# A change to a kernel

A Trainium2 kernel in Tile. Each change is traced through the code before it is run; then its result is given, and at the end why.

## The inputs

From the reference program:

~~~python
D_MODEL = 1024
BATCH = 1
SEQ = 512
DEPTH = 1
HG_WIDTH = D_MODEL // 2
HG_HEAD_DIM = 128
HG_HEADS = HG_WIDTH // HG_HEAD_DIM
ML_WIDTH = D_MODEL - HG_WIDTH
ML_V_DIM = 128
ML_HEADS = ML_WIDTH // ML_V_DIM
ML_QK_DIM = ML_V_DIM // 2
D_MIX = HG_WIDTH + ML_WIDTH
CONV_WIDTH = 4
D_FF = 2816
CHUNK = 64
EPS = 1e-6
SPLIT_SIZES = (HG_WIDTH, HG_WIDTH, HG_WIDTH, HG_WIDTH,
               ML_HEADS * ML_QK_DIM, ML_HEADS * ML_QK_DIM,
               ML_WIDTH, ML_WIDTH,
               ML_HEADS, ML_HEADS)
D_IN = 4 * HG_WIDTH + 2 * ML_HEADS * ML_QK_DIM + 2 * ML_WIDTH + 2 * ML_HEADS
kernel_name = "hymba_hgrn2_mlstm_macaron_sandwich"
_drawn_inputs = setup_inputs
def setup_inputs(seed: int = 0) -> dict:
    key = jax.random.key(seed)
    ks = jax.random.split(key, 16)
    nrm = jax.random.normal
    gate_bias = jnp.concatenate([
        0.1 * nrm(ks[8], (DEPTH, ML_HEADS)),
        jnp.linspace(3.0, 6.0, ML_HEADS)[None, :] + 0.1 * nrm(ks[9], (DEPTH, ML_HEADS))], axis=-1)
    return {
        "x": nrm(ks[0], (BATCH, SEQ, D_MODEL), jnp.float32),
        "norm_pre": 1.0 + 0.05 * nrm(ks[1], (DEPTH, 3, D_MODEL)),
        "norm_post": 1.0 + 0.05 * nrm(ks[2], (DEPTH, 3, D_MODEL)),
        "ffn1_w_in": nrm(ks[3], (DEPTH, D_MODEL, 2 * D_FF)) * D_MODEL ** -0.5,
        "ffn1_w_out": nrm(ks[4], (DEPTH, D_FF, D_MODEL)) * D_FF ** -0.5,
        "w_mix_in": nrm(ks[5], (DEPTH, D_MODEL, D_IN)) * D_MODEL ** -0.5,
        "conv_w": nrm(ks[6], (DEPTH, CONV_WIDTH, 2 * ML_HEADS * ML_QK_DIM)) * CONV_WIDTH ** -0.5,
        "conv_b": 0.02 * nrm(ks[7], (DEPTH, 2 * ML_HEADS * ML_QK_DIM)),
        "mlstm_gate_bias": gate_bias,
        "hgrn_lb_logits": 0.5 * nrm(ks[10], (DEPTH + 1, HG_WIDTH)),
        "hgrn_norm": 1.0 + 0.05 * nrm(ks[11], (DEPTH, HG_WIDTH)),
        "mlstm_norm": 1.0 + 0.05 * nrm(ks[12], (DEPTH, ML_WIDTH)),
        "w_mix_out": nrm(ks[13], (DEPTH, D_MIX, D_MODEL)) * D_MIX ** -0.5,
        "ffn2_w_in": nrm(ks[14], (DEPTH, D_MODEL, 2 * D_FF)) * D_MODEL ** -0.5,
        "ffn2_w_out": nrm(ks[15], (DEPTH, D_FF, D_MODEL)) * D_FF ** -0.5,
    }
def setup_inputs(seed=0):
    import zlib
    import numpy as np
    out = dict(_drawn_inputs(seed))
    spreads = {}
    factors = {'conv_b': 4.876}
    for name, (base, spread) in spreads.items():
        noise = np.random.default_rng([zlib.crc32(name.encode()), seed]).standard_normal(out[name].shape)
        drawn = base * np.exp(spread * noise) if base else spread * noise
        out[name] = __import__('jax').numpy.asarray(drawn.astype(out[name].dtype))
    for name, factor in factors.items():
        out[name] = (out[name] * factor).astype(out[name].dtype)
    return out
~~~

## The kernel

This version passes the check below. Parts that the changes do not touch are left out, as marked.

~~~python
from collections import deque
from contextlib import ExitStack, contextmanager
import concourse.bass as bass
import concourse.tile as tile
from concourse import mybir
from concourse.masks import make_identity
F32 = mybir.dt.float32
F32R = mybir.dt.float32r
AF = mybir.ActivationFunctionType
ALU = mybir.AluOpType
PSUM = bass.MemoryType.PSUM
P = 128
T = 512
D = 1024
FF = 2816
NT = T // P
ND = D // P
NF = FF // P
EPS = 1e-6
RAW, WBUF, PAD, LATE, NEXT, FRONT, STEP = 3, 4, 128, 112, 64, 96, 16
PAIRS = NF // 2
HALF = T // 2
KH = ND // 2
QUARTER = 256
FILL = (6, 5, 2, 2)
NH = 4
W = 512
# ... lines 28 to 33 left out
HEADS = [("c1", 0), ("c3", 0), ("c2", 0), ("c4", 0), ("p1", 1), ("e1", 0), ("e3", 0)]
HEADS += [("e2", 0), ("p1", 2), ("p2", 1), ("e4", 0), ("p2", 2)]
ORDER = HEADS + [("p5", 1), ("p5", 2), ("p6", 1), ("p6", 2), ("p3", 1), ("p7", 1), ("p3", 2), ("p4", 1), ("p7", 2)]
for _t in range(HEAD, PAIRS):
    if _t == FILLED:
        ORDER += [("p1", _t), ("p5", _t), ("p4", _t - 1), ("p2", _t), ("p6", _t), ("p1", _t + 1), ("p3", _t), ("p7", _t)]
    else:
        ORDER += [("p1", _t)] * (_t != FILLED + 1) + [("p5", _t), ("p4", _t - 1)] + [(p, _t) for p in ("p6", "p2", "p3", "p7")]
# ... lines 42 to 48 left out
SUMS = {0: (("p1", 0), ("p2", 0)), 1: (("p1", 1), ("p6", 0))}
for _r in range(2, PAIRS):
    _s, _t, _n = SEQ[_r - 1], SEQ[_r], [t for t in SEQ[_r + 1 : _r + 2] if t not in ONCE]
    SUMS[_t] = (("p3", _s) if _t in ONCE else ("p1", _t)), ("p4", _s)
# ... lines 53 to 55 left out
    else:
        ORDER2 += [("p6", _t)] + ([("p1", t) for t in _n] if _t in ONCE else [("p2", _t)])
    ORDER2 += [("p3", _t)] + [("p1", t) for t in _n if _t not in ONCE] + [("p7", _t)]
# ... lines 59 to 66 left out
LAST, APART, TWICE = {"f1": 4, "f2": 2}, (5, 7, 9), (5, 9)
# ... lines 68 to 72 left out
LIES = {"any": (0, -16, -80, 48), "mix": (-16, 0, -80, 48), "out": (-80, 48, 0, -16)}
class Load:
    def __init__(self, key, src, a, b, ring="raw", depth=3, ahead=3, group=None):
        self.key, self.src, self.a, self.b, self.ring, self.depth, self.ahead = key, src, a, b, ring, depth, ahead
        self.group = group
class Item:
    def __init__(self, key, loads, rows=None, adds=(), dst=None, sums=False):
        self.key, self.loads, self.rows, self.adds, self.dst, self.sums = key, loads, rows, adds, dst, sums
        self.reads = {key, *(k for pair in adds for k in pair)}
class Layer:
    def __init__(self, ctx, tc, aps):
        self.tc, self.nc = tc, tc.nc
        self.__dict__.update(aps)
        nc = self.nc
        pool = lambda name, **kw: ctx.enter_context(tc.tile_pool(name=name, bufs=1, **kw))
        self.cp, self.wp, self.sp, self.psp = pool("cp"), pool("wp"), pool("sp"), pool("psp", space=PSUM)
        self.uid, self.hold = 0, ()
        self.wt, self.free, self.slot = None, deque(), {}
        self.ident = self.cp.tile([P, P], F32, name="ident")
        make_identity(nc, self.ident)
        self.nhalf = self.cp.tile([P, 8], F32, name="nhalf")
        nc.gpsimd.memset(self.nhalf, -0.5)
        self.xs = self.cp.tile([P, NT, D], F32, name="xs")
        xq = {n: self.cp.tile([P, 2 * D + 2 * STEP * (n == 0)], F32R, name=f"xq{n}") for n in (1, 2, 3, 0)}
        self.xt = [xq[n] for n in range(4)]
        self.xq = [t[:, : 2 * D].rearrange("p (b k t) -> p b k t", b=2, k=KH) for t in self.xt]
        x0 = self.xt[0].rearrange("p (b x) -> p b x", b=2)[:, :, :D].rearrange("p b (k t) -> p b k t", k=KH)
        self.xh = [x0, *self.xq[1:]]
        self.prm = self.cp.tile([P, 36], F32, name="prm")
        self.dram = dram = ctx.enter_context(tc.tile_pool(name="sums", bufs=1, space=bass.MemoryType.DRAM))
        self.sums_of = {
            (f, h, k2): dram.tile([P, 4, QUARTER], F32, name=f"{f}sums{h}_{k2}")
            for f in ("f1", "f2") for h in range(2) for k2 in OUT[f][h] if k2 in QUARTERED[f][h]
        }
    def nm(self, s):
        self.uid += 1
        return f"{s}_{self.uid}"
    def ps(self):
        return self.psp.tile([P, 512], F32, tag="ps", bufs=8, name=self.nm("ps"))
    def col(self, n=1):
        return self.sp.tile([P, n], F32, tag=f"col{n}", bufs={1: 12}.get(n, 4), name=self.nm("col"))
    def gain(self, tag, row):
        g = self.cp.tile([P, D], F32, tag=tag, bufs=1, name=self.nm(tag))
        self.nc.sync.dma_start(g, row.broadcast_to([P, D]))
# ... lines 117 to 122 left out
        self.row = self.hf[:, 14:16, :].rearrange("p a t -> p (a t)")
# ... lines 124 to 126 left out
    def gain_row(self, row, h):
        v = slice(512 * h, 512 * h + 512)
# ... lines 129 to 135 left out
    def spin(self, n, x):
        for _ in range(n):
            self.nc.tensor.matmul(self.spare[:, :P], x, x, start=True, stop=True)
    def mm3(self, ps, sh, sl, mh, ml, start, stop, **kw):
        mm = self.nc.tensor.matmul
        mm(ps, sh, mh, start=start, stop=False, **kw)
        mm(ps, sh, ml, start=False, stop=False, **kw)
        mm(ps, sl, mh, start=False, stop=stop, **kw)
    def xop(self, k, part, t0, t1):
        q = self.xq[2 * (t0 // HALF) + k // KH]
        return q[:, part, k % KH, t0 % HALF : (t1 - 1) % HALF + 1]
    def weights(self, items):
# ... lines 148 to 150 left out
        for n, it in enumerate(self.items):
# ... lines 152 to 159 left out
        for ld in order:
            ring = rings.setdefault(ld.ring, [])
            before = ring[-ld.depth] if len(ring) >= ld.depth else None
            at = -1 if before is None else users[before.key][-1]
            ats[ld] = max(at, users[ld.key][0] - ld.ahead, ats[ring[-1]] if ring else -1)
            ring.append(ld)
            if ld.group is not None:
                latest[ld.group] = max(latest.get(ld.group, -1), at)
# ... lines 168 to 171 left out
    def load_due(self, n):
        lds = self.due.pop(n, ())
        for ld in lds:
            pool = self.wp if ld.ring == "raw" else self.hpool
# ... lines 176 to 186 left out
    def load(self, ld):
        self.loaded = self.nc.sync.dma_start(self.raw[ld.key], ld.src)
        if ld.key[:2] == ("f1", "out"):
            self.loaded1 = self.loaded
    def lie(self, kind):
        used = [o for _, o, _ in self.slot.values()]
        at = LIES[kind]
        first = 1 + (kind == "out")
        tries = [(n, d) for n in self.free for d in (at[:first] if n < 2 else at[first - 1 :: -1])]
        for n, d in tries + [(n, d) for d in at[first:] for n in self.free]:
            o = FRONT + 2 * D * n + d
            if o + 2 * D <= self.wt.shape[1] and all(abs(o - a) >= 2 * D for a in used):
                return n, o
    def split(self):
# ... lines 201 to 203 left out
        _, a, b = raw.shape
        if it.dst:
            w = it.dst()
        else:
            if self.wt is None:
                self.wt = self.wp.tile([P, 2 * D * WBUF + FRONT + PAD], F32R, name="w")
# ... lines 210 to 213 left out
            w = self.wt[:, o : o + 2 * D].rearrange("p (b k t) -> p b k t", b=2, k=a)
            self.slot[id(w)] = n, o, w
        hi, lo = self.both(w)
        if it.sums:
            raw, hi, lo = (self.flat(v)[:, QUARTER:] for v in (raw, hi, lo))
        self.ready.append((w, it.dst is not None))
        rows = it.rows
        if rows is None:
            nc.scalar.copy(hi, raw)
            yield
            self.low = nc.vector.tensor_tensor(lo, raw, hi.bitcast(F32), op=ALU.subtract)
        else:
            for j in range(a):
                nc.scalar.activation(hi[:, j], raw[:, j], AF.Copy, scale=rows[:, j : j + 1])
            yield
            for j in range(a):
                nc.vector.scalar_tensor_tensor(
                    lo[:, j], raw[:, j], rows[:, j : j + 1], hi[:, j].bitcast(F32), op0=ALU.mult, op1=ALU.subtract
                )
        with self.behind(*self.hold):
            for out, other in it.adds:
                o, c = self.raw[out], self.raw[other]
                late = out[1] >= (HEAD if out[0] == "f1" else 1)
                added = (nc.vector if late else nc.gpsimd).tensor_tensor(o, o, c, op=ALU.add)
# ... lines 238 to 241 left out
        yield
# ... lines 243 to 249 left out
    def place(self, t, o):
        return t[:, o : o + 2 * D].rearrange("p (b k t) -> p b k t", b=2, k=KH)
    def feed(self, most=WBUF):
        while self.items and self.alive + sum(not own for _, own in self.ready) < most:
            for _ in self.split():
# ... lines 255 to 264 left out
            self.free.append(self.slot.pop(id(w))[0])
    def rpow(self, ss, a, b):
        nc = self.nc
        n = ss.shape[1]
        m, r = self.col(n), self.col(n)
        nc.gpsimd.tensor_scalar(m, ss, a, b, op0=ALU.mult, op1=ALU.add)
        nc.gpsimd.tensor_tensor(r, m, self.nhalf[:, :n], op=ALU.pow)
        return r
    def turn(self, src, h):
        pt = self.ps()
        for c in range(4):
# ... lines 276 to 290 stand in the diff
        self.nc.scalar.copy(dst[:, 0], pv)
        yield
        self.nc.vector.tensor_tensor(dst[:, 1], pv, dst[:, 0].bitcast(F32), op=ALU.subtract)
        yield
        self.nc.scalar.copy(self.xf[h][:, :, v], pv)
        yield
    def sums(self, i, src):
        nc = self.nc
        v = slice((i % 2) * P, (i % 2 + 1) * P)
        f = [x[:, :, v] for x in self.xf]
# ... lines 301 to 307 stand in the diff
        if not self.second:
            hi(a21, p0)
        hi(two, p1)
        nc.scalar.copy(a22, p1)
        if not self.second:
            lo(a21, p0)
        self.lowed = lo(two, p1)
        yield
        sub(p1, p0, a22)
        sub(p0, p0, f[0])
        hi(s3, p0)
        lo(s3, p0)
        yield
        sub(p0, f[0], p1)
        hi(s1, p1)
        lo(s1, p1)
        yield
        hi(s2, p0)
        sub(p1, f[1], p0)
        lo(s2, p0)
        yield
        hi(s4, p1)
        lo(s4, p1)
# ... lines 331 to 338 stand in the diff
        else:
            self.gs.append(self.sums(i, src))
            next(self.gs[-1])
    def junk(self):
        return self.sp.tile([P, 512], F32, tag="junk", bufs=1, name=self.nm("junk"))
    def rms(self, parts, scale=1.0, n=2):
        nc = self.nc
        s2 = 1.0 / (scale * scale)
        b = s2 * EPS
        for h in range(n):
            ss, m = self.col(), self.col()
            out = self.junk()[:, : parts[h].shape[1]]
            self.square = nc.scalar.activation(out, parts[h], AF.Square, accum_out=ss)
            nc.gpsimd.tensor_scalar(m, ss, s2 / D, b, op0=ALU.mult, op1=ALU.add)
            b = m
            yield
        r = self.col()
        self.pow = nc.gpsimd.tensor_tensor(r, b, self.nhalf[:, :1], op=ALU.pow)
        yield r
    def pre(self, i, g, turned=False):
        r, xn = self.root(i, turned)
# ... lines 360 to 362 left out
    def root(self, i, turned=False):
        x = self.xs[:, i, :]
        parts = [x[:, :512], x[:, 512:]]
        *_, r = self.rms(parts[::-1] if turned else parts)
        if i % 2:
            xn = self.hf[:, 16:18, :].rearrange("p a t -> p (a t)")
        else:
            xn = self.sp.tile([P, D], F32, tag="xn", bufs=1, name=self.nm("xn"))
        return r, xn
    def scaled(self, i, g, r, xn, h):
        v = slice(512 * h, 512 * h + 512)
        scaled = self.nc.vector.scalar_tensor_tensor(xn[:, v], self.xs[:, i, v], r, g[:, v], op0=ALU.mult, op1=ALU.mult)
        self.normed = [self.square, scaled]
    def post0(self, pieces, g, scale):
        y, parts = self.st("y"), []
        rms = self.rms(parts, scale, 2 * len(pieces))
        for ps, v in pieces:
            parts.append(ps)
            next(rms)
            self.nc.vector.tensor_tensor(y[:, v], ps, g[:, v], op=ALU.mult)
        return y, parts, rms
    def post1(self, i, y, parts, rms, pieces, g, out=None):
        nc = self.nc
        for ps, v in pieces:
            parts.append(ps)
            next(rms)
            o = ps if out is None else out[:, v]
            nc.vector.tensor_tensor(o, ps, g[:, 512 + v.start : 512 + v.stop], op=ALU.mult)
        r = next(rms)
        late = (1, pieces[0][0] if out is None else out)
        turned, added = out is None and i == NT - 1, None
        for h, v in (late, (0, y)) if turned else ((0, y), late):
            x = self.xs[:, i, 512 * h : 512 * h + 512]
            with self.behind(*[added] * (turned and added is not None)):
                added = nc.vector.scalar_tensor_tensor(x, v, r, x, op0=ALU.mult, op1=ALU.add)
        self.added = [self.square, added]
    @contextmanager
    def behind(self, *instructions):
        with ExitStack() as stack:
            for i in instructions:
                stack.enter_context(self.tc.issue_after(i.ins))
            yield
    def last(self, mm, ys, pieces, g, after, trans, head, out=lambda i: ()):
# ... lines 406 to 414 left out
    def in_mm(self, ps, w, t0, t1):
        hs = [(t, t + HALF) for t in range(t0, t1, HALF)]
        for k in range(ND):
            self.in_k(ps, w, k, hs)
    def in_k(self, ps, w, k, hs):
        mm = self.nc.tensor.matmul
        for n, (a, b) in enumerate(((0, 0), (0, 1), (1, 0))):
            for m, (u0, u1) in enumerate(hs):
                mm(
                    ps[:, u0:u1], w[:, a, k, :], self.xop(k, b, u0, u1),
                    start=k + n + m == 0, stop=k == ND - 1 and n == 2, skip_group_check=True,
                )
    def head_pass(self, t, m):
        if t == len(self.head):
            self.head.append((self.pull(), self.ps()))
        (w, ps), (a, b) = self.head[t], ((0, 0), (0, 1), (1, 0))[m]
        for k in range(ND):
            self.nc.tensor.matmul(
                ps[:, :HALF], w[:, a, k, :], self.xop(k, b, 0, HALF), start=m + k == 0, stop=m == 2 and k == ND - 1
            )
    def head4(self, trans, scaled):
        self.head = []
        lows = [self.low]
        self.full_split()
        with self.behind(*lows, self.low):
            scaled(2, 0)
        with self.behind(self.added[0]):
            self.full_split()
            with self.behind(self.low):
# ... lines 444 to 453 left out
    def open_ffn(self, ctx, second=False):
# ... lines 455 to 458 left out
        self.xf = [self.hf[:, j : j + 2, :].rearrange("p a (b t) -> p (a b) t", t=HALF) for j in (NF - 4, NF - 2)]
        sq = [hp.tile([P, 2 * D + PAD], F32R, tag="s", bufs=3, name=self.nm("sq")) for _ in range(3)]
        self.sq = [self.both(self.place(t, LATE)) for t in sq]
        xq = [self.both(x) for x in self.xh]
        self.stay = [self.place(t, NEXT) for t in sq]
        self.left = {"p1": xq[0], "p2": xq[1], "p4": xq[3], "p5": xq[2], "p6": self.sq[0], "p7": self.sq[2], "p3": self.sq[1]}
        self.left.update({"c1": xq[0], "c2": xq[1], "c3": xq[0], "c4": xq[1]})
        self.left.update({"e1": xq[2], "e2": xq[3], "e3": xq[2], "e4": xq[3]})
        self.gs, self.held, self.copies = [], {}, []
        self.hs, self.bank, self.later, self.u, self.had = deque(), {}, deque(), {}, set()
    def prod(self, p, t, feed=True):
# ... lines 470 to 472 left out
        into = {"p2": "p1", "p4": "p5", "c2": "c1", "c4": "c3", "e2": "e1", "e4": "e3"}.get(p, p)
        if p == "p3" and t >= self.filled:
            into = "p6"
        ps = self.bank[into, t] = self.bank.get((into, t)) or self.ps()
# ... lines 477 to 494 left out
        had, bank, nc = self.had, self.bank, self.nc
# ... lines 496 to 545 left out
        for _ in range(4):
# ... lines 547 to 551 left out
        for _ in range(2):
# ... lines 553 to 680 left out
        for _ in self.split():
# ... lines 682 to 717 left out
        self.nc.vector.tensor_tensor(lo, src, hi.bitcast(F32), op=ALU.subtract)
    def h_tile(self, k2, dst=None):
        hi, lo = dst or self.s_place()
        src = self.hf[:, 2 * k2 : 2 * k2 + 2, :]
        self.two_parts(hi, lo, src)
        return hi, lo
    def h_quarters(self, k2, n=None):
        src = self.by_chunk(k2)
        once = lambda pool, tag, bufs, o: pool.tile([P, D], F32R, tag=tag, bufs=bufs, name=self.nm("once"))[:, o:]
        if n is not None:
            parts = self.x_place(n)
        else:
            places = [(self.wp, "raw", RAW, P - 2 * STEP), (self.cp, "gpre", 1, STEP // 2)]
            parts = [once(*places[k2 in APART and m]) for m in range(2)]
        parts = [v[:, : 3 * QUARTER].rearrange("p (k c t) -> p k c t", c=2, t=P) for v in parts]
# ... lines 733 to 748 left out
    def s_tile(self, f):
        parts = self.s_place()
        self.two_parts(*parts, f)
        parts = [t.rearrange("p k (c u t) -> p k u c t", u=2, t=P) for t in parts]
# ... lines 753 to 778 left out
    def ffn_out(self, gpost_row, scale, after, trans, head):
# ... lines 780 to 783 left out
        low = self.low
# ... lines 785 to 806 left out
        def plain(C, w, h, i, v, begin):
            hi, lo = ([t[:, kk * 512 : (kk + 1) * 512] if len(t.shape) == 2 else t[:, kk] for kk in range(2)] for t in h)
# ... lines 809 to 823 left out
        def quartered(C, M, a, s, begin, early):
# ... lines 825 to 831 left out
            v, at = self.pull(), (1, 0, 2, 3)
# ... lines 833 to 840 left out
        def common(M, t):
            p1, q, x, y = t
# ... lines 843 to 859 left out
        for half in range(2):
            C = [[self.ps() for _ in range(2)] for _ in range(2)]
            M, T, left = None, None, len(QF[half])
            for m, k2 in enumerate(OF[half][: PAIRS - LF * half]):
                more(n + 2)
                h, sums = made.popleft()
                if sums:
                    begin = M is None
                    if begin:
                        M = {p: self.ps() for p in ("p1", "p5", "p7", "p6")}
                    quartered(C, M, h, sums, begin, half and OF[1][m : m + 2] == list(TWICE)[::-1])
                    left -= 1
                    if left == 0:
                        T = common(M, [self.hf[:, j, :] for j in ROWS] if half else [self.st("c") for _ in range(4)])
# ... lines 874 to 916 left out
        for _ in range(n):
# ... lines 918 to 927 left out
        w, ps = self.pull(), self.ps()
# ... lines 929 to 938 left out
    def t_mm(self, ps, w, k, kk, i, turned=None):
        s = (i * P, (i + 1) * P)
        xh, xl = (turned[i // 2, k // KH][:, b, k % KH, :] if turned and i % 2 else self.xop(k, b, *s) for b in range(2))
# ... lines 942 to 964 left out
    def mix_items(self):
        w, wo = self.w_mix_in[0], self.w_mix_out[0]
        made = []
        def item(src, a, b, rows=None):
# ... lines 969 to 973 left out
        pair = lambda m, k2, c0: m[k2 * 2 * P : (k2 + 1) * 2 * P, c0 : c0 + 512].rearrange("(k p) d -> p k d", p=P)
# ... lines 975 to 982 left out
    def ffn_items(self, name, w_in, w_out):
# ... lines 984 to 999 left out
        def load(t, r, group=None, once=None):
# ... lines 1001 to 1004 left out
            src = w_in[k * 4 * P : (k + 1) * 4 * P, c0 : c0 + 2 * P].rearrange("(k p) f -> p k f", p=P)
            key = (name, t, r) if once is None else (name, t, r, once)
            return Load(key, src, KH, 2 * P, *ring, 8, group)
        if second:
# ... lines 1009 to 1012 left out
            for n, (p, t) in enumerate(ORDER2):
                key = (name, t, place[p]) + ((once.index((p, t)),) if (p, t) in once else ())
                dst = (lambda n=2 * (n == 0): self.stay[n]) if n < 2 else None
                made.append(Item(key, own.get((p, t), ()), None, adds.get((p, t), ()), dst))
        else:
            own = {("p1", t): [load(t, r) for r in "abdc"] for t in range(2, PAIRS)}
            own["c1", 0] = [load(t, r, None if (t, r) == (0, "d") else name) for t in range(2) for r in "acbd"]
            stay = {"c1": 2, "c3": 0, "c4": 1}
            for p, t in ORDER:
                if p[0] == "e":
                    continue
                dst = (lambda n=stay[p]: self.stay[n]) if p in stay else None
                made.append(Item((name, t, place[p]), own.get((p, t), ()), None, adds.get((p, t), ()), dst))
        for h in range(2):
            for k2 in OUT[name][h]:
                src = w_out[k2 * 2 * P : (k2 + 1) * 2 * P, h * 512 : (h + 1) * 512].rearrange("(k p) d -> p k d", p=P)
                key = (name, "out", h, k2)
                four = k2 in QUARTERED[name][h]
                made.append(Item(key, [Load(key, src, 2, 512, "raw2", 5, 8)], sums=four))
                if four:
                    key, src = (*key, "sums"), self.sums_of[name, h, k2].rearrange("p (a j) f -> p a (j f)", a=2)
                    made.append(Item(key, [Load(key, src, 2, 512, "raw2", 5, 8)]))
# ... lines 1035 to 1037 left out
    def lower_bound(self):
        nc, mc = self.nc, self.cp
# ... lines 1040 to 1043 left out
        nc.vector.tensor_tensor(e0, l0, mx, op=ALU.subtract)
        nc.vector.tensor_tensor(e1, l1, mx, op=ALU.subtract)
# ... lines 1046 to 1053 left out
    def small_params(self):
        nc = self.nc
        mc = self.cp
# ... lines 1057 to 1071 left out
        self.one = mc.tile([P, 1], F32, name="one")
# ... lines 1073 to 1075 left out
    def masks(self, mc, mb):
# ... lines 1077 to 1079 left out
        for n, c in enumerate(LEVELS):
# ... lines 1081 to 1094 left out
    def forget_gates(self, mb):
# ... lines 1096 to 1108 left out
        for p, f in enumerate(fs):
# ... lines 1110 to 1119 left out
        for p, f in enumerate(fs):
            G = mb.tile([P, 2, T], F32, tag="G", bufs=2, name=self.nm("G"))
            for a in range(2):
                for c in range(NT):
                    s = slice(c * P, (c + 1) * P)
# ... lines 1125 to 1129 left out
    def hgrn_decays(self, p):
# ... lines 1131 to 1133 left out
        nc.vector.tensor_tensor(H, G, H, op=ALU.subtract)
# ... lines 1135 to 1140 left out
            G.rearrange("p a (c t) -> p a c t", c=NT)[:, :, 1:, :], AF.Exp,
        )
        d = self.sp.tile([P, 2, T], F32, tag="xn", bufs=1, name=self.nm("ek"))
        parity = lambda t: t.rearrange("p (n o) s -> p n o s", o=2)
        for odd, out in enumerate((parity(chunks(d))[:, :, 0], parity(chunks(d))[:, :, 1, ::-1])):
            e, h = (parity(t)[:, :, odd] for t in (end, chunks(H)))
            nc.vector.tensor_tensor(out, e.broadcast_to([P, 4, P]), h, op=ALU.subtract)
        nc.scalar.activation(d, d, AF.Exp)
        return d
    def hgrn_edges(self, p, d):
# ... lines 1151 to 1160 stand in the diff
        c = LEVELS[n]
        q, kk, G = self.q[p], self.kk[p], self.G[p]
        blk = lambda t: t.rearrange("p a t -> p (a t)").rearrange("p (b two c) -> p b two c", two=2, c=c)
        qe = self.st("qe")
        qe3 = qe.rearrange("p (b c) -> p b c", c=c)
        if c > 1:
            ref = blk(G)[:, :, 0, c - 1 : c].broadcast_to([P, 512 // c, c])
            nc.vector.tensor_tensor(qe3, blk(G)[:, :, 1, :], ref, op=ALU.subtract)
            el = self.st("el").rearrange("p (m s) -> p m s", s=P)
            for odd in range(2):
                halves = lambda t: t.rearrange("p m (b two c) -> p m b two c", two=2, c=c)[:, :, :, 0, :]
                chunk = lambda t: halves(t.rearrange("p a (c o s) -> p (a c) o s", o=2, s=P)[:, :, odd, :])
                g = chunk(G)
                nc.vector.tensor_tensor(
                    halves(el[:, :, ::-1] if odd else el), g[:, :, :, c - 1 : c].broadcast_to(g.shape), chunk(kk), op=ALU.subtract
# ... lines 1176 to 1180 left out
        yield
# ... lines 1182 to 1184 left out
        yield
# ... lines 1186 to 1188 left out
        else:
            for m in range(NT):
                v = slice(m * P, (m + 1) * P)
                nc.tensor.matmul(sc[:, v], ke[:, m, :], qe[:, v], start=True, stop=True)
        yield
        two = lambda t: t.rearrange("p m (x c) -> p m x c", c=c)
        so = self.sT[:, 8 * p : 8 * p + 8, :].rearrange("p (m o) t -> p m (o t)", o=2)
        so = so.rearrange("p m (x two c) -> p m x two c", two=2, c=c)[:, :, :, 1, :]
        mk = self.mask[:, n].rearrange("p o t -> p (o t)")[:, None, :].broadcast_to([P, NT, P])
        nc.vector.copy_predicated(so, two(mk), two(sc.rearrange("p (m t) -> p m t", m=NT)))
        yield
    def hgrn_levels(self, p, kes, per, then=lambda: None):
        L = [self.hgrn_level(p, n, kes[n % 2]) for n in range(len(LEVELS))]
        N = len(L)
        next(L[0])
        next(L[0])
        self.hgrn_diag(p)
        self.fill(per // 2)
        next(L[0])
        d = self.hgrn_decays(p)
        self.fill(per // 2)
        next(L[1])
        next(L[0])
        self.fill(per)
        for n in range(1, N, 2):
            if n > 1:
                next(L[n])
            next(L[n])
            next(L[n + 1])
            if n > 1:
                next(L[n - 2])
                next(L[n - 1])
            next(L[n + 1])
            self.fill(2 * per)
            next(L[n])
            next(L[n + 1])
# ... lines 1225 to 1227 left out
        next(L[N - 2])
        next(L[N - 1])
    def hgrn_diag(self, p):
        nc = self.nc
        kr = self.st("kr").rearrange("p (a n s) -> p a n s", a=2, n=2)
        nc.scalar.copy(kr, self.kk[p].rearrange("p a (n o s) -> p a n o s", o=2, s=P)[:, :, :, 1, ::-1])
        for a in range(2):
            sc = self.ps()
            for c in range(NT):
                s = slice(c * P, (c + 1) * P)
# ... lines 1238 to 1240 left out
            two = lambda t: t.rearrange("p (n o s) -> p n (o s)", o=2, s=P)
            nc.vector.copy_predicated(
                two(self.sT[:, 4 * h : 4 * h + 4, :].rearrange("p n s -> p (n s)")),
                self.eye.rearrange("p o s -> p (o s)")[:, None, :].broadcast_to([P, 2, 2 * P]), two(sc),
            )
    def hgrn_states(self):
        nc = self.nc
        banks = [self.ps() for _ in range(NT - 1)]
        for c, ps in enumerate(banks):
            for h in range(NH):
                nc.tensor.matmul(
                    ps[:, h * P : (h + 1) * P], self.kdt[:, h, c * P : (c + 1) * P], self.vh[:, c, h, :], start=True, stop=True
                )
        for c, ps in enumerate(banks):
# ... lines 1255 to 1263 left out
    def gate_weights(self, mc, mb):
        nc = self.nc
        raw = mb.tile([P, ND, 8], F32, name="graw")
        nc.sync.dma_start(raw, self.w_mix_in[0][:, MG : MG + 8].rearrange("(k p) f -> p k f", p=P))
        self.gw = mb.tile([P, ND, 100], F32R, name="gw")
        nc.gpsimd.memset(self.gw.bitcast(I32), 0)
        for g in range(2):
            hi, lo = (self.gw[:, :, c0 + 32 * g : c0 + 32 * g + 4] for c0 in (0, 64))
            r = raw[:, :, 4 * g : 4 * g + 4]
            nc.gpsimd.tensor_copy(hi, r)
            nc.gpsimd.tensor_tensor(lo, r, hi.bitcast(F32), op=ALU.subtract)
    def job_rows(self):
        ps = self.ps()[:100]
        self.make_sums()
        for k in range(ND):
            for n in range(2):
                for m in range(2):
                    v = slice(HALF * m, HALF * (m + 1))
                    self.nc.tensor.matmul(
                        ps[:, v], self.gw[:, k, :], self.xop(k, n, HALF * m, HALF * (m + 1)),
                        start=k + n + m == 0, stop=k == ND - 1 and n == 1, skip_group_check=True,
                    )
            if k % 2 == 1 and k < ND - 1:
                yield
        self.z = self.mb.tile([36, 2, T], F32, tag="tmp", bufs=1, name="z")
        self.nc.scalar.copy(self.z[:, 1], ps[64:100])
        self.nc.vector.scalar_tensor_tensor(self.z[:, 0], ps[0:36], self.gb, self.z[:, 1], op0=ALU.add, op1=ALU.add)
        self.got.add("rows")
        yield
    def gate_rows(self, mc):
# ... lines 1294 to 1302 left out
        nc.vector.scalar_tensor_tensor(lf, x, 0.0, lf, op0=ALU.min, op1=ALU.subtract)
        nc.vector.tensor_tensor_scan(B, self.one[32:36].broadcast_to([4, T]), lf, 0.0, op0=ALU.mult, op1=ALU.add)
        nc.vector.tensor_copy(b, B)
        nc.vector.tensor_tensor(i, i, b, op=ALU.subtract)
# ... lines 1307 to 1317 left out
        def by_tokens():
            self.aT = mc.tile([P, NT, NH], F32, name="aT")
            self.emT = mc.tile([P, NT, NH], F32, name="emT")
            for out, rows in ((self.aT, first), (self.emT, least)):
                for c in range(NT):
                    nc.sync.dma_start(out[:, c, :], rows[:, c * P : (c + 1) * P].rearrange("h p -> p h"))
        return by_tokens
    def spread_maxima(self):
        self.m = []
        for n, tag in enumerate(("gpre", "gpost")):
            m = self.cp.tile([P, 2, T], F32, tag=tag, bufs=1, name=self.nm("m"))
            self.nc.sync.dma_start(m, self.maxima[None, 2 * n : 2 * n + 2, :].broadcast_to([P, 2, T]))
            self.m += [m[:, a].rearrange("p (c t) -> p c t", c=NT) for a in range(2)]
    def conv(self, n, ps):
        nc = self.nc
        x = self.st("cx")
        nc.scalar.copy(x, ps)
        self.turned_x(n // 2, n % 2)
        tap = lambda j: self.prm[:, 4 * j + n : 4 * j + n + 1]
        y = self.qk[:, n, :]
# ... lines 1338 to 1341 left out
    def mlstm_head(self, h):
# ... lines 1343 to 1346 left out
        nc.vector.tensor_tensor(e4, self.aT[:, :, h : h + 1].broadcast_to([P, NT, P]), m, op=ALU.subtract)
        end = self.mend[:, h, :].rearrange("p (c o) -> p c o", o=1)
        nc.vector.tensor_copy(end, m[:, :, P - 1 : P])
        r = slice(64 * (h % 2), 64 * (h % 2) + 64)
        d = self.qdm[r, h // 2].rearrange("p (c t) -> p c t", c=3)
        nc.vector.tensor_tensor(d, end[r, :3].broadcast_to([64, 3, P]), m[r, 1:], op=ALU.subtract)
# ... lines 1353 to 1357 left out
        yield
        o = 64 * (h % 2)
        sc = self.ps()
        for c in range(NT):
            s = slice(c * P, (c + 1) * P)
            nc.tensor.matmul(sc[:, s], self.qk[o : o + 64, 2 + h // 2, s], self.qk[o : o + 64, h // 2, s], start=True, stop=True)
            yield
        nc.vector.scalar_tensor_tensor(self.pT[:, h, :], sc, 0.125, e, op0=ALU.mult, op1=ALU.mult)
        yield
    def mlstm_scores(self, mc):
# ... lines 1368 to 1373 left out
        next(H[0])
        next(H[1])
        for h in range(0, NH, 2):
            self.fill(3)
            for g in H[h + 2 : h + 4]:
                next(g)
            self.fill(3)
            for _ in range(NT + 1):
                next(H[h])
                next(H[h + 1])
        nc.vector.tensor_tensor(w, self.aT, self.mend.rearrange("p h c -> p c h"), op=ALU.subtract)
        nc.scalar.activation(w, w, AF.Exp)
        self.kw = mc.tile([P, 2, 3, P], F32, name="kw")
        self.C = mc.tile([P, 2, 3, 258], F32, name="C")
        nc.gpsimd.memset(self.C, 0.0)
        dcs = self.sp.tile([P, 8], F32, tag="col2", bufs=4, name="dcs")[:, :4].rearrange("p (q c) -> p q c", q=2)
        for a in range(2):
            r = slice(64 * a, 64 * a + 64)
            n = self.mend[r].rearrange("p (q a) c -> p q a c", a=2)[:, :, a, :]
# ... lines 1393 to 1402 stand in the diff
            nc.vector.tensor_tensor(
                self.kw[:, p].rearrange("p c (a d) -> p (c a) d", a=2),
                turned[p][:, : 3 * P].rearrange("p (n d) -> p n d", d=64),
                wp[:, :, None].broadcast_to([P, 6, 64]),
                op=ALU.mult,
            )
            d = self.qdm[:, p, :]
            nc.vector.scalar_tensor_tensor(d, self.qk[:, p, P:], 0.125, d, op0=ALU.mult, op1=ALU.mult)
            self.fill(3)
        banks = {}
        for c in range(3):
            for p in range(2):
                if c < 2:
                    for at in ((0, p), (1, p)) if c == 0 else ((2, p),):
                        ps = banks[at] = self.ps()
                        for a in range(2):
                            r = slice(64 * a, 64 * a + 64)
                            nc.tensor.matmul(
                                ps[r, :129], self.kw[:, p, at[0], r], self.vm[:, at[0], 2 * p + a, :], start=True, stop=True
                            )
            for p in range(2):
                ps = banks[c, p]
                for a in range(2):
                    r = slice(64 * a, 64 * a + 64)
                    v = slice(129 * a, 129 * a + 129)
# ... lines 1428 to 1434 left out
    def hgrn_values(self, c):
# ... lines 1436 to 1444 left out
        yield
# ... lines 1446 to 1448 left out
        yield
        y = self.y[:, c, :W]
        for h in range(NH):
            v = slice(h * P, (h + 1) * P)
            nc.vector.scalar_tensor_tensor(y[:, v], ph[:, v], f[:, h : h + 1], y[:, v], op0=ALU.mult, op1=ALU.mult)
        yield
    def mlstm_values(self, c):
        nc = self.nc
        s = slice(c * P, (c + 1) * P)
# ... lines 1458 to 1470 left out
        yield
# ... lines 1472 to 1481 left out
        yield
        for p in range(2):
            nc.vector.tensor_tensor(
                self.y[:, c, W + 256 * p : W + 256 * p + 256].rearrange("p (a v) -> p a v", a=2),
# ... lines 1486 to 1489 left out
        yield
    def chunks(self, make, n):
        G = [make(c) for c in range(NT)]
        for s in range(NT + 2):
            for back in (2, 1, 0):
                if 0 <= s - back < NT:
                    next(G[s - back])
            self.fill(n)
    def mixer(self):
# ... lines 1499 to 1501 left out
        with tc.tile_pool(name="ma", bufs=1) as ma:
            self.vh = ma.tile([P, NT, NH, P], F32, name="vh")
            self.qk = ma.tile([P, NT, T], F32, name="qk")
            self.sT = ma.tile([P, 16, P], F32, name="sT")
            self.qd = ma.tile([P, NH, 3 * P], F32, name="qd")
            self.kdt = ma.tile([P, NH, 3 * P], F32, name="kdt")
            self.S = self.kdt.rearrange("p h (c v) -> p h c v", v=P)
            self.eend = ma.tile([P, 16], F32, name="eend")
            with tc.tile_pool(name="mb", bufs=1) as mb:
# ... lines 1511 to 1513 left out
                self.xr1 = ma.tile([P, 2, D], F32R, tag="vm", bufs=1, name="xr1")
# ... lines 1515 to 1521 left out
                self.jobs.append(self.job_t("hi", lambda i, ps: nc.scalar.copy(self.vh[:, i].rearrange("p h v -> p (h v)"), ps), self.xr))
# ... lines 1523 to 1533 left out
                self.until("rows")
                nc.scalar.activation(self.qk, self.qk, AF.Silu)
                self.hgrn_levels(1, kes, FILL[1], self.gate_rows(ma))
            with tc.tile_pool(name="mc", bufs=1) as mc:
                self.y = mc.tile([P, NT, D], F32, name="y")
                self.jobs.append(self.job_t("hg", lambda i, ps: nc.scalar.activation(self.y[:, i, :W], ps, AF.Silu)))
                self.until("hi")
                self.spread_maxima()
                self.hgrn_states()
                self.mlstm_scores(mc)
                self.jobs.append(self.job_t("mo", self.gate_mo))
                self.chunks(self.mlstm_values, FILL[2])
# ... lines 1546 to 1553 stand in the diff
            self.vm = ma.tile([P, NT, NH, 129], F32, tag="vm", bufs=1, name="vm")
            self.nc.gpsimd.memset(self.vm[:, :, :, P : P + 1], 1.0)
        self.nc.scalar.copy(self.vm[:, i, :, :P], ps.rearrange("p (h v) -> p h v", h=NH))
    def gate_mo(self, i, ps):
        nc = self.nc
        g = self.st("mo")
        nc.scalar.activation(g, ps, AF.Sigmoid)
        y = self.y[:, i, W:]
        nc.vector.tensor_tensor(y, y, g, op=ALU.mult)
    def mix_out0(self):
        self.g = self.gain("gpost", self.norm_post[0][1:2, :])
        acc = [self.ps() for _ in range(NT)]
        self.ys = []
# ... lines 1567 to 1574 stand in the diff
                if part:
                    self.ys.append(self.post0([(acc[i], slice(0, 512))], self.g, 1.0))
            for w in ws:
                self.drop(w)
    def mix_out1(self, *then):
        acc = [self.ps() for _ in range(NT)]
        ws = [self.pull() for _ in range(4)]
        def mm4(i):
            for k2, w in enumerate(ws):
                for kk in range(2):
                    self.t_mm(acc[i], w, 2 * k2 + kk, kk, i)
                if i == NT - 1:
                    self.drop(w)
                yield 3 - k2
        self.last(mm4, self.ys, lambda i: [(acc[i], slice(0, 512))], self.g, *then)
def layer(tc, aps):
    with ExitStack() as ctx:
# ... lines 1592 to 1600 left out
        def norm(i, row=None):
# ... lines 1602 to 1612 left out
        def trans(i):
            L.to_t(i, xn[i])
        def trans_s(i):
            L.to_s(i, xn[i])
        def store(i):
            for h in range(2):
                v = slice(512 * h, 512 * h + 512)
                nc.sync.dma_start(out[0, i * P : (i + 1) * P, v], L.xs[:, i, v])
        with ExitStack() as f1:
            L.open_ffn(f1)
            with tc.manual_schedule():
                first = L.start_loads()
                L.warm()
                for i in range(NT):
                    for h in range(2):
                        v = slice(512 * h, 512 * h + 512)
# ... lines 1629 to 1637 left out
                gp[0] = L.cp.tile([P, D], F32, tag="gpre", bufs=1, name=L.nm("gpre"))
# ... lines 1639 to 1653 left out
def kernel(**inputs):
# ... lines 1655 to 1665 left out
    for i, (shape, dtype) in enumerate(_OUTS):
# ... lines 1667 to 1672 left out
~~~

## The check

Each version is built for the chip and then run in the instruction-level simulator with its race detector on. The run must end, and the outputs must be finite and agree with the reference within bounds. A version can fail by a data race, a semaphore race, a deadlock, NaN or inf, wrong values, a read of memory that it has not written, or a refusal by the build. The simulator fills memory that was never written with NaN and refuses most reads of bytes that still belong to an earlier tile. Tile gives a tile its slot at its first write; tiles of one tag take their slots in the order in which the code first writes them, while other ready work may be reordered; a deadlock over slots is found when the kernel is built.

## Change 1, to the kernel above

~~~diff
--- before.py
+++ after.py
@@ -276,15 +276,32 @@
             k = 4 * h + c
             self.nc.tensor.transpose(pt[:, c * P : (c + 1) * P], src[:, k * P : (k + 1) * P], self.ident)
         return pt.rearrange("p (c t) -> p c t", c=4)
+    def turns(self, *srcs):
+        pts = [self.ps() for _ in srcs]
+        for c in range(len(srcs[0])):
+            for swap in range(2):
+                for r in range(2):
+                    n, rows = r ^ swap, slice(64 * r, 64 * r + 64)
+                    self.nc.tensor.transpose(
+                        pts[n][:, c * P + 64 * r : c * P + 64 * r + 64], srcs[n][c][rows], self.ident[rows, rows]
+                    )
+        return pts
+    def tiles(self, src, n=4):
+        return [src[:, k * P : (k + 1) * P] for k in range(n)]
+    def turned(self, *srcs):
+        return [pt.rearrange("p (c t) -> p c t", c=4) for pt in self.turns(*(self.tiles(src) for src in srcs))]
     def two(self, dst, i, src):
         v = slice((i % 2) * P, (i % 2 + 1) * P)
         self.nc.scalar.copy(dst[:, 0, :, v], src)
         self.low = self.nc.vector.tensor_tensor(dst[:, 1, :, v], src, dst[:, 0, :, v].bitcast(F32), op=ALU.subtract)
-    def to_t(self, i, src, halves=(0, 1)):
-        for h in halves:
-            self.two(self.xq[2 * (i // 2) + h], i, self.turn(src, h))
-    def part(self, i, h, src):
-        pv = self.turn(src, h)
+    def to_t(self, i, src):
+        for h, pv in enumerate(self.turned(src[:, :512], src[:, 512:])):
+            self.two(self.xq[2 * (i // 2) + h], i, pv)
+    def to_t2(self, i, h, srcs):
+        for n, pv in enumerate(self.turned(*srcs)):
+            self.two(self.xq[2 * (i // 2) + h], i + n, pv)
+    def part(self, i, h, src, pv=None):
+        pv = pv or self.turn(src, h)
         v = slice(i * P, (i + 1) * P)
         dst = self.xh[h][:, :, :, v]
         yield
@@ -301,7 +318,7 @@
         sub = lambda out, a, b: nc.vector.tensor_tensor(out, a, b, op=ALU.subtract)
         hi = lambda dst, src: nc.scalar.copy(dst[0][:, :, v], src)
         lo = lambda dst, src: sub(dst[1][:, :, v], src, dst[0][:, :, v].bitcast(F32))
-        p1, p0 = self.turn(src, 1), self.turn(src, 0)
+        p1, p0 = self.turned(src[:, 512:], src[:, :512])
         a22 = self.hf[:, 10 + i, :].rearrange("p (c t) -> p c t", c=KH)
         s1, s2, s3, s4 = self.left["e1"], self.sq[0], self.sq[2], self.sq[1]
         a21, two = self.left["e1"], self.left["e2"]
@@ -331,8 +348,8 @@
         yield
     def to_s(self, i, src):
         if i < 2:
-            for h in range(2):
-                g = self.part(i, h, src)
+            for h, pv in enumerate(self.turned(src[:, :512], src[:, 512:])):
+                g = self.part(i, h, src, pv)
                 for _ in range(3):
                     next(g)
                 self.copies.append(g)
@@ -1151,10 +1168,7 @@
         nc = self.nc
         qd = self.qd[:, 2 * p : 2 * p + 2, :]
         nc.vector.tensor_tensor(qd, self.q[p][:, :, P:], qd, op=ALU.mult)
-        for a in range(2):
-            pt = self.ps()
-            for c in range(NT - 1):
-                nc.tensor.transpose(pt[:, c * P : (c + 1) * P], d[:, a, c * P : (c + 1) * P], self.ident)
+        for a, pt in enumerate(self.turns(*(self.tiles(d[:, a], NT - 1) for a in range(2)))):
             nc.scalar.copy(self.kdt[:, 2 * p + a, :], pt[:, : 3 * P])
     def hgrn_level(self, p, n, ke):
         nc = self.nc
@@ -1393,10 +1407,7 @@
             nc.vector.tensor_tensor(dcs[r], n[:, :, 0:2], n[:, :, 1:3], op=ALU.subtract)
         nc.scalar.activation(dcs, dcs, AF.Exp)
         nc.scalar.activation(self.qdm, self.qdm, AF.Exp)
-        turned = [self.ps() for _ in range(2)]
-        for p, pt in enumerate(turned):
-            for c in range(3):
-                nc.tensor.transpose(pt[:, c * P : (c + 1) * P], self.qk[:, 2 + p, c * P : (c + 1) * P], self.ident)
+        turned = self.turns(*(self.tiles(self.qk[:, 2 + p], 3) for p in range(2)))
         for p in range(2):
             wp = self.col(8)[:, :6]
             nc.vector.tensor_copy(wp.rearrange("p (c a) -> p c a", a=2), w[:, :3, 2 * p : 2 * p + 2])
@@ -1546,8 +1557,8 @@
                 self.until("hg")
                 self.chunks(self.hgrn_values, FILL[3])
                 self.until("mo")
-                for i in range(NT):
-                    self.to_t(i, self.y[:, i], (0,))
+                for i in (0, 2):
+                    self.to_t2(i, 0, [self.y[:, i + n, :W] for n in range(2)])
                 self.mix_out0()
     def values_mv(self, ma, i, ps):
         if i == 0:
@@ -1567,8 +1578,8 @@
         for part in range(2):
             ws = [self.pull() for _ in range(2)]
             for i in range(NT):
-                if part:
-                    self.to_t(i, self.y[:, i], (1,))
+                if part and i % 2 == 0:
+                    self.to_t2(i, 1, [self.y[:, i + n, W:] for n in range(2)])
                 for n, w in enumerate(ws):
                     for kk in range(2):
                         self.t_mm(acc[i], w, 2 * (2 * part + n) + kk, kk, i)
~~~

### Trace

1. Hunks in order.
- Hunk 1 adds `turns`, `tiles`, `turned`. Each 128×128 transpose becomes two transposes of 64 source partitions, alternating between two `ps` tiles. `to_t` loses `halves`, `to_t2` is new, `part` gains `pv`.
- Hunk 2: `sums` takes `p1, p0` from `turned(src[:, 512:], src[:, :512])`.
- Hunk 3: `to_s` turns both halves first and hands each view to `part` as `pv`.
- Hunk 4: `hgrn_edges` uses `turns` on three tiles of `d[:, 0]` and `d[:, 1]`.
- Hunk 5: `mlstm_scores` uses `turns` on three tiles of `qk[:, 2]` and `qk[:, 3]`.
- Hunk 6: the mixer calls `to_t2(i, 0, ...)` for i = 0, 2 on `y[:, :, :W]`.
- Hunk 7: `mix_out0` calls `to_t2(i, 1, ...)` at even i on `y[:, :, W:]`.

2. Do the halves rebuild the full transpose? With `n = r ^ swap` and A = `pts[0]`, B = `pts[1]`, chunk c = 0 issues:
- swap 0, r 0: A, rows 0:64, columns 0:64
- swap 0, r 1: B, rows 64:128, columns 64:128
- swap 1, r 0: B, rows 0:64, columns 0:64
- swap 1, r 1: A, rows 64:128, columns 64:128

Chunk 1 shifts the columns by 128; chunk 3 ends at 384 + 64 + 64 = 512. A [64, 128] source transposes to [128, 64], so token 64r + j lands in column cP + 64r + j, as before. Each column is written once, and none is left unwritten.

3. Are the operands legal? The source slice and `self.ident[rows, rows]` both start at partition 64r, and that diagonal block is a 64×64 identity. The output starts at PSUM partition 0, is 64 fp32 columns wide and stays in one bank. By the Trainium skill ("TensorE: Matmul & The Clock Gate"), the row position of a tile follows the operands' start partition at 0/32/64/96, and the column position follows the output's. So r = 0 is row tile 0 and r = 1 is row tile 64, both allowed positions.

4. Do the written-bits spoil a bank? Every transpose writes its own columns and nothing accumulates. A later first-write in the bank clears bits, and the data stays. The readers are ScalarE and VectorE, which read the data regardless. That suspicion is closed by the disjoint column ranges of step 2.

5. Can two row tiles write one bank together? The sequence over chunks 0 and 1, as bank and row tile:
A0, B64, B0, A64, A0, B64, B0, A64.
- Pair 1–2 (A0, B64): different banks, safe to overlap.
- Pair 2–3 (B64, B0): the same bank B, all four quadrants, different row tiles, adjacent.
- Pair 3–4 (B0, A64): different banks.
- Pair 4–5 (A64, A0): the same bank A, different row tiles, adjacent across the chunk boundary.
- - Writes 1 and 4 (A0, A64) also share a bank across row tiles, with two instructions between them.

The last chunk repeats B64, B0. The Trainium skill ("PSUM — Partial Sum Buffer") states that different row tiles may not access one bank at the same time, that software must synchronise them, and that such writes into one bank and quadrant raise the collision error at four or more fp32 columns. Disjoint columns do not help. Each write here is 64 columns over 128 partitions.

6. Does anything order them? All eight instructions sit on TensorE, and Tile gives two TensorE instructions queue order only, which does not cover different row tiles. The Trainium skill ("TensorE: Matmul & The Clock Gate") says matmuls start and end in program order, while those on distinct row groups run concurrently, a few nanoseconds apart in start. So B0 (write 3) cannot start before B64 (write 2) starts, but it does not have to let B64 finish. Its only row-group predecessor is A0, which began just before B64. Write 3 can therefore stream into bank B while write 2 still does. The loop body holds the `transpose` call alone: no semaphore, no drain, no reader between the writes. Each bank receives both row tiles in any issue order, so a reordering by the scheduler cannot remove the sharing. This is an unordered PSUM bank conflict.

7. How does the passing code treat row tiles? In `mlstm_head`, `o = 64 * (h % 2)` picks the row tile and each head takes its own `sc = self.ps()`, one bank per row tile. The `ps[r, :129]` matmuls in `mlstm_scores` slice output partitions, which are column tiles in different quadrants. `turns` differs from both: `pts[n]` takes r = 0 and r = 1.

8. `pv = pv or self.turn(src, h)`. In `to_s`, `pv` is a rearranged view, and `or` asks for its truth value. How the view class answers is not in the printed lines, so nothing rests on it. If true, `pv` is used; half h comes from `src[:, :512]` or `src[:, 512:]`, matching `k = 4 * h + c`.

9. `sums`: `srcs[0]` is the upper half, so `p1` is half 1 and `p0` half 0, as before. Two `ps` tiles were already live there together.

10. Hunks 4 and 5. `tiles(d[:, a], 3)` gives columns 0:128, 128:256, 256:384. The copy reads `pt[:, : 3 * P]`, and `turned[p][:, : 3 * P]` likewise: exactly the 384 written columns. `d` and `qk` are written before, at the same places as in the old code. Both calls carry the sequence of step 5.

11. `to_t2`. For i = 0: `xq[h]`, tiles 0 and 1, `v` = 0:128 and 128:256. For i = 2: `xq[2 + h]`, tiles 2 and 3. These equal the old destinations. In `mix_out0`, part 1, tile 1's half is now written at i = 0. Part 0 read k = 0..3 (`xq[0]`, `xq[2]`); part 1 reads k = 4..7 from `xq[1]`, `xq[3]`, written before `t_mm` for both tiles of the pair. `y[:, 1, W:]` is complete after `until("mo")`. Tile tracks these SBUF dependences.

12. Slots of `ps` (`bufs=8`). `mix_out0` holds four `acc` plus two from `turns`: six, and the `acc` tiles are released by `post0`. `to_s` for i < 2 keeps both `pv` until the deferred `xf` copy in `self.copies`, as the old loop also did. `to_t` and `hgrn_edges` now need two slots at once where one sufficed; both are released by copies that follow directly in the code. The banks held by surrounding callers are in lines left out. SBUF use does not grow.

13. Weighing. Values, shapes and coverage are right, and no printed line gives a slot cycle or an illegal operand. The fault is in steps 5 and 6: every call of `turns` writes one bank from row tiles 64 and 0 with queue order alone. It is present on every schedule, from the first `to_s` or `to_t`. A build refusal over the 64-row transpose or `pv or` is possible and would come earlier, but the printed lines do not show one. The version should fail as a PSUM bank conflict reported by the race detector.

Verdict before the run: it fails with a data race (chance of passing: 30 in 100).

### Result

The version failed with a data race.

~~~text
PsumBankConflict: PSUM bank conflict (core 0): PE WRITE(ps_45_332) and the earlier PE WRITE(ps_45_332) both use PSUM bank 6, partitions 0-31, and nothing orders them: the earlier instruction is PE instruction #102 and engine PE is only synchronized with PE instructions through #28. PSUM collision: two Tensor Engine matmuls from different row tiles (stationary operands at SBUF partitions 64 and 0, tiling mode 64x128) write the same PSUM bank quadrant (partitions 0-127 and 0-127) without ordering. The PE array runs different row tiles of one tiling mode concurrently; on trn2 this is NRT error 1004 (PSUM_COLLISION) at 4 or more fp32 columns per matmul and silently wrong sums at 1-2 columns.
Prior Instruction I-334 :  PE Matmult out=[dt.float32@ps_45_332_set+64:[[512, 128], [1, 64]]] in=[dt.float32@ident_67_set+8256:[[128, 64], [1, 64]], dt.float32@xn_39_285_set+65536:[[1024, 64], [1, 128]]] start_tensor_calc=True stop_tensor_calc=True is_transpose=True tile_size=(64, 128) tile_position=(64, 0) 
Current Instruction I-335 :  PE Matmult out=[dt.float32@ps_45_332_set:[[512, 128], [1, 64]]] in=[dt.float32@ident_67_set:[[128, 64], [1, 64]], dt.float32@xn_39_285_set:[[1024, 64], [1, 128]]] start_tensor_calc=True stop_tensor_calc=True is_transpose=True tile_size=(64, 128) tile_position=(0, 0) 
~~~

## Trying a fix

Steps 5 and 6 found it: I-334 and I-335 write `ps_45_332`, bank 6, from row tiles 64 and 0, PE synchronized only through #28. A repair needs one row position per bank; splitting the source's columns in `turns` supplies it for all its callers.

~~~diff
--- before.py
+++ after.py
@@ -284,5 +284,5 @@
                     n, rows = r ^ swap, slice(64 * r, 64 * r + 64)
                     self.nc.tensor.transpose(
-                        pts[n][:, c * P + 64 * r : c * P + 64 * r + 64], srcs[n][c][rows], self.ident[rows, rows]
+                        pts[n][rows, c * P : (c + 1) * P], srcs[n][c][:, rows], self.ident
                     )
         return pts
~~~

Each source becomes [128, 64] and each output [64, 128], so the row position is always 0 and the halves are column tiles on disjoint quadrants, as in the `ps[r, :129]` matmuls. Two halves still cover each bank with the same layout, and slot counts stay unchanged. Remaining risks are the transpose's acceptance of output partition 64 and a later fault that the first one hid; the existing column-tile use makes passing likely. Chance of passing: 85 in 100.

The patched version was refused by the build.

~~~text
DOES NOT COMPILE: (Matmult: I-334)Source Kernel "kernel:"File "kernel.py",line 285 [INTERNAL_ERROR] [NCC_IBIR151] PSUM partition on transpose matrix multiplication outputs must be 0, got partition 64 instead!
[cut]
~~~

### A second try, on top of the first

The first patch fell short: its choice of column tiles put half of the outputs at PSUM partition 64, and I-334 is refused by NCC_IBIR151, which demands partition 0 for transpose outputs. The race was not re-run, so the build hides that answer. With r = 1, `rows` is 64:128, and `pts[n][rows, ...]` starts there; the message is cut below. The restriction names only transpose multiplications. The passing kernel already writes `ps[r, :129]` from `self.kw[:, p, at[0], r]` by an ordinary matmul at partition 64. A repair needs the same transposition outside transpose mode, keeping one row position. `matmul` with `srcs[n][c][:, rows]` stationary and `self.ident` moving gives that [64, 128] block. Going back to row tiles with one bank each would scatter every source over two banks and change all readers.

~~~diff
--- before.py
+++ after.py
@@ -283,6 +283,6 @@
                 for r in range(2):
                     n, rows = r ^ swap, slice(64 * r, 64 * r + 64)
-                    self.nc.tensor.transpose(
-                        pts[n][rows, c * P : (c + 1) * P], srcs[n][c][:, rows], self.ident
+                    self.nc.tensor.matmul(
+                        pts[n][rows, c * P : (c + 1) * P], srcs[n][c][:, rows], self.ident, start=True, stop=True
                     )
         return pts
~~~

The product of the column slice's transpose and the identity is the same block, in an ordinary matmul of a form the kernel already builds. Row position 0 leaves no row-tile conflict, and halves of one bank lie in different quadrants. Each write closes its group; a later start clears bits but leaves data. Slots stay as they were. Remaining risks are a later fault still hidden and fp32 product rounding, which the bounds should absorb. Chance of passing: 84 in 100.

The patched version passed the check.

The pass confirms that column tiles from ordinary matmuls remove the reported conflict, that the build takes them at partition 64, and that the outputs stay within bounds; it was not run on a chip. The patch cures the fault for every caller of `turns` and keeps the alternation over two banks. It gives up transpose mode and row tiles: the blocks are now fp32 products with `self.ident`. Neither one row position per bank nor leaving transpose mode was the only repair: a wait between the two row tiles of a bank, or the former 128-row transposes, would also keep the rule; the wait was not run. No run tested a hunk alone.

## Why change 1 failed

The rule is the one of the Trainium skill's PSUM page, and the first message repeats it: different row tiles of one tiling mode must not write one bank and quadrant unsynchronised, whatever the columns. Before the change, each of these transposes took all 128 rows, so they brought no two row tiles to a bank. A chip would be harmed: the message gives error 1004 on trn2 at four or more fp32 columns, and these writes have 64 (not run on a chip).

The trace in hindsight. Steps 5 and 6 decided it, and both hold: pair 2–3 is the reported pair. The first run settles that the build accepts the 64-row transposes (steps 3 and 13) and finds no slot deadlock (step 12, which rested on left-out callers). The doubt in step 8 over `pv or` did not stop the build, and the patched version passes with that expression in place. The value claims of steps 9 to 11 were not tested in the failing run; the patched version, which keeps those callers, bears them out within the check's bounds. The row halves of step 2 were replaced before any run reached the comparison. The stated chance of passing was high for a fault that step 13 called present on every schedule.

To carry over. When a change splits a transpose or matmul into row tiles (such as operands starting at partitions 0 and 64), list bank and row tile for each TensorE write in order. Two row tiles of one tiling mode that write the same bank and quadrant with no wait between them can collide, even on disjoint columns. Column tiles may share a bank in different quadrants, but the build refuses a float32 transpose, as these are, whose output starts at a PSUM partition other than 0.
